# A change to a kernel

A Trainium2 kernel in Tile for eight cores. Each change is traced through the code before it is run; then its result is given, and at the end why.

## The inputs

From the reference program:

~~~python
D_MODEL = 1024
BATCH = 1
SEQ = 512
DEPTH = 1
N_ATTN_HEADS = 8
SUB_HEAD_DIM = 64
V_HEAD_DIM = 2 * SUB_HEAD_DIM
ATTN_WIDTH = N_ATTN_HEADS * V_HEAD_DIM
ROPE_THETA = 10000.0
Q_BLOCK = 128
LAMBDA_BASE = 0.8
LAMBDA_AMP = 0.6
LAMBDA_RATE = 0.3
LRU_WIDTH = 1024
LRU_BLOCKS = 8
LRU_BLOCK_DIM = LRU_WIDTH // LRU_BLOCKS
CONV_WIDTH = 4
CONV_PAD_LEFT = (CONV_WIDTH - 1) // 2
CONV_PAD_RIGHT = CONV_WIDTH - 1 - CONV_PAD_LEFT
LRU_C = 8.0
N_DIRECTIONS = 2
N_GATED_BRANCHES = 2
PROJ_WIDTH = 3 * ATTN_WIDTH + 2 * LRU_WIDTH + N_GATED_BRANCHES * D_MODEL
SPLIT_POINTS = (ATTN_WIDTH, 2 * ATTN_WIDTH, 3 * ATTN_WIDTH,
                3 * ATTN_WIDTH + LRU_WIDTH, 3 * ATTN_WIDTH + 2 * LRU_WIDTH)
N_GROUPS = 4
EXPERTS_PER_GROUP = 4
N_EXPERTS = N_GROUPS * EXPERTS_PER_GROUP
TOP_K_IN_GROUP = 2
EXPERT_HIDDEN = 512
TOKEN_BLOCK = 128
RMS_EPS = 1e-6
kernel_name = "hybrid_diffattn_rglru_hmoe_encoder"
~~~

The reference program's inputs, by name, type and shape, before any split over the cores:

~~~text
x: bfloat16 [1, 512, 1024]
norm1_gain: bfloat16 [1, 1024]
w_in: bfloat16 [1, 1024, 7168]
b_gates: bfloat16 [1, 2048]
q_norm_gain: bfloat16 [1, 64]
k_norm_gain: bfloat16 [1, 64]
lambda_q1: bfloat16 [1, 64]
lambda_k1: bfloat16 [1, 64]
lambda_q2: bfloat16 [1, 64]
lambda_k2: bfloat16 [1, 64]
attn_subln_gain: bfloat16 [1, 128]
w_attn_o: bfloat16 [1, 1024, 1024]
conv_w: bfloat16 [1, 4, 1024]
conv_b: bfloat16 [1, 1024]
lru_wa: bfloat16 [1, 2, 8, 128, 128]
lru_ba: bfloat16 [1, 2, 1024]
lru_wi: bfloat16 [1, 2, 8, 128, 128]
lru_bi: bfloat16 [1, 2, 1024]
lru_lambda: bfloat16 [1, 2, 1024]
w_lru_o: bfloat16 [1, 1024, 1024]
w_out: bfloat16 [1, 1024, 1024]
norm2_gain: bfloat16 [1, 1024]
w_group_router: bfloat16 [1, 1024, 4]
b_group_router: bfloat16 [1, 4]
w_expert_router: bfloat16 [1, 1024, 16]
b_expert_router: bfloat16 [1, 16]
w_expert_gate: bfloat16 [1, 16, 1024, 512]
w_expert_up: bfloat16 [1, 16, 1024, 512]
w_expert_down: bfloat16 [1, 16, 512, 1024]
~~~

## The kernel

This version passes the check below. Parts that the changes do not touch are left out, as marked.

~~~python
import math
import numpy as np
import concourse.bass as bass
from concourse import mybir
F32 = mybir.dt.float32
F16 = mybir.dt.float16
BF = mybir.dt.bfloat16
I32 = mybir.dt.int32
ACT = mybir.ActivationFunctionType
ALU = mybir.AluOpType
AX = mybir.AxisListType
CORES = ("core_a", "core_b", "hbm")
# ... lines 13 to 18 stand in the diff
        "lru_wa": (None, None, CORES, None, None),
        "lru_wi": (None, None, CORES, None, None),
        "lru_ba": (None, None, CORES),
        "lru_bi": (None, None, CORES),
        "lru_lambda": (None, None, CORES),
        "conv_w": (None, None, CORES),
        "conv_b": (None, CORES),
        "w_expert_gate": (None, None, None, ("core_b", "hbm")),
        "w_expert_up": (None, None, None, ("core_b", "hbm")),
        "w_expert_down": (None, None, ("core_b", "hbm"), None),
    }
def _tables():
    pos = np.arange(S, dtype=np.float32)
    inv = (10000.0 ** (-np.arange(0, 64, 2, dtype=np.float32) / 64)).astype(np.float32)
    ang = pos[:, None] * inv[None, :]
    cs = np.stack([np.cos(ang), np.sin(ang)]).astype(np.float32)
    return np.ascontiguousarray(cs.reshape(2, 4, 128, 32).transpose(2, 0, 1, 3))
def kernel(tc, ins, outs):
    nc = tc.nc
    V, A, P, T = nc.vector, nc.scalar, nc.gpsimd, nc.tensor
    out = outs[0]
# ... lines 40 to 46 stand in the diff
        def ps(dt=F32):
            return pp.tile([128, 512 if dt == F32 else 1024], dt, tag="ps", name="ps")
        pid = nc.sync.partition_id()
        vr1 = fp.tile([8, 128], BF, name="vr1")
        nc.scalar.dma_start(out=vr1[:], in_=ins["norm1_gain"][0].rearrange("(a b) -> a b", b=128))
        x_sb = fp.tile([128, 4, D], BF, tag="A8", name="x_sb")
        xin = ins["x"][0].rearrange("(t p) d -> p t d", p=128)
        for t in range(4):
            nc.sync.dma_start(out=x_sb[:, t, :], in_=xin[:, t, :])
        w_in = ins["w_in"][0]
        wq = fp.tile([128, 8, 8, 128], BF, tag="W", name="wq")
        def load_w(j):
            nc.sync.dma_start(
                out=wq[:, :, j, :],
                in_=w_in[:, bass.ds(pid * 128 + j * 1024, 128)].rearrange("(k p) n -> p k n", p=128),
            )
        id32 = sb.tile([128, 128], F32, name="id32")
        P.memset(id32[:], 0.0)
        P.affine_select(out=id32[:], in_=id32[:], compare_op=ALU.not_equal, fill=1.0, base=0, pattern=[[-1, 128]], channel_multiplier=1)
        idb = sb.tile([128, 128], BF, name="idb")
        P.memset(idb[:], 0.0)
        P.affine_select(out=idb[:], in_=idb[:], compare_op=ALU.not_equal, fill=1.0, base=0, pattern=[[-1, 128]], channel_multiplier=1)
        vr = fp.tile([16, 128], BF, name="vr")
        V.memset(vr[:], 0.0)
        pidg = nc.gpsimd.partition_id()
        lam_in = fp.tile([128, 6, 64], BF, name="lam_in")
        for i, n in enumerate(("q_norm_gain", "k_norm_gain")):
            nc.gpsimd.dma_start(out=lam_in[:, 4 + i, :], in_=ins[n][0].partition_broadcast(128))
        nc.gpsimd.dma_start(out=vr[0:4, :], in_=ins["conv_w"][0])
        nc.gpsimd.dma_start(out=vr[4:5, :], in_=ins["conv_b"][:, :])
        nc.gpsimd.dma_start(out=vr[5:7, :], in_=ins["lru_ba"][0])
        nc.gpsimd.dma_start(out=vr[7:9, :], in_=ins["lru_bi"][0])
        nc.gpsimd.dma_start(out=vr[9:11, :], in_=ins["lru_lambda"][0])
        bg = ins["b_gates"][0].rearrange("(a c) -> a c", a=2)
        nc.gpsimd.dma_start(out=vr[11:13, :], in_=bg[:, bass.ds(pidg * 128, 128)])
        nc.gpsimd.dma_start(out=vr[13:14, :], in_=ins["attn_subln_gain"][:, :])
        load_w(0)
        load_w(1)
        load_w(2)
        tabs = fp.tile([128, 2, 4, 32], F32, name="tabs")
        nc.sync.dma_start(out=tabs[:], in_=nc.inline_tensor(_tables(), name="ropetab")[:])
        load_w(3)
        lw = fp.tile([128, 2, 2, 128], BF, name="lw")
        nc.sync.dma_start(out=lw[:, 0], in_=ins["lru_wa"][0, :, 0].rearrange("d i o -> i d o"))
        nc.sync.dma_start(out=lw[:, 1], in_=ins["lru_wi"][0, :, 0].rearrange("d i o -> i d o"))
        load_w(4)
        load_w(5)
        load_w(6)
        for i, n in enumerate(("lambda_q1", "lambda_k1", "lambda_q2", "lambda_k2")):
            nc.sync.dma_start(out=lam_in[:, i, :], in_=ins[n][0].partition_broadcast(128))
        br = sb.tile([64, 20], BF, name="br")
        nc.sync.dma_start(out=br[:, 0:4], in_=ins["b_group_router"][0].partition_broadcast(64))
        nc.sync.dma_start(out=br[:, 4:20], in_=ins["b_expert_router"][0].partition_broadcast(64))
        x_own = sb.tile([64, D], BF, name="x_own")
        nc.sync.dma_start(out=x_own[:], in_=ins["x"][0, bass.ds(pid * 64, 64), :])
        n2g = sb.tile([128, 8], BF, name="n2g")
        nc.sync.dma_start(out=n2g[:], in_=ins["norm2_gain"][0].rearrange("(p k) -> p k", k=8))
        wr = sb.tile([128, 8, 20], BF, name="wr")
        nc.sync.dma_start(out=wr[:, :, 0:4], in_=ins["w_group_router"][0].rearrange("(p k) n -> p k n", k=8))
        nc.sync.dma_start(out=wr[:, :, 4:20], in_=ins["w_expert_router"][0].rearrange("(p k) n -> p k n", k=8))
        w_ao = sb.tile([128, 8, D], BF, name="w_ao")
        w_lo = sb.tile([128, 8, D], BF, name="w_lo")
        w_ou = sb.tile([128, 8, 8, 128], BF, name="w_ou")
# ... lines 110 to 113 left out
        wg = sb.tile([128, 8, 8, 128], BF, name="wg")
        wu = sb.tile([128, 8, 8, 128], BF, name="wu")
# ... lines 116 to 120 left out
        id16 = sb.tile([128, 128], F16, name="id16")
        V.tensor_copy(id16[:], id32[:])
        ones = sb.tile([128, 128], F32, name="ones")
        V.memset(ones[:], 1.0)
# ... lines 125 to 128 left out
        def rsqrt(dst, a, scale):
            pr = a.shape[0]
            A.activation(dst, a, ACT.Ln, bias=eps_t[:pr], scale=scale)
            A.activation(dst, dst, ACT.Exp, scale=-0.5)
        def newton(y, a, scale):
            pr, n = a.shape
            g = wk.tile([128, 4], F32, tag="nwg", name="nwg")[:pr, :n]
            t = wk.tile([128, 4], F32, tag="nwt", name="nwt")[:pr, :n]
            V.tensor_scalar(g, a, -0.5 * scale, -0.5 * EPS, ALU.mult, ALU.add)
            V.tensor_tensor(t, y, y, ALU.mult)
            V.tensor_tensor(t, t, g, ALU.mult)
            V.scalar_tensor_tensor(y, t, 1.5, y, ALU.add, ALU.mult)
        pv = ps(BF)
        T.transpose(pv[:, 0:8], vr1[:], idb[0:8, 0:8])
# ... lines 143 to 145 left out
        for t in range(4):
            if t < 2:
                junk = wk.tile([128, D], BF, tag="f", bufs=5, name="junk")
                A.activation(junk[:], x_sb[:, t, :], ACT.Square, accum_out=ss[:, t : t + 1])
            else:
                junk2 = wk.tile([128, D], BF, tag="f", bufs=5, name="junk2")
                V.scalar_tensor_tensor(junk2[:], x_sb[:, t, :], 1.0, x_sb[:, t, :], ALU.mult, ALU.mult, accum_out=ss[:, t : t + 1])
        xh = fp.tile([128, 8, S], F16, name="xh")
        xl = fp.tile([128, 8, S], F16, tag="B8", name="xl")
        for k in range(8):
            p = ps(BF)
            for t in range(4):
                T.transpose(p[:, t * 128 : t * 128 + 128], x_sb[:, t, k * 128 : k * 128 + 128], idb[:])
            A.activation(xh[:, k, :], p[:, 0:512], ACT.Copy, scale=vg[:, k : k + 1])
            V.scalar_tensor_tensor(xl[:, k, :], p[:, 0:512], vg[:, k : k + 1], xh[:, k, :], ALU.mult, ALU.subtract)
        rx = fp.tile([128, 4], F32, name="rx")
        rsqrt(rx[:], ss[:], 1.0 / D)
        newton(rx[:], ss[:], 1.0 / D)
        def proj_qk(t):
            p = ps()
            for k in range(8):
                for h, src in enumerate((xh, xl)):
                    T.matmul(p[:, 0:256], lhsT=src[:, k, t * 128 : t * 128 + 128], rhs=wq[:, k, 0:2, :].rearrange("p a b -> p (a b)"), start=(k == 0 and h == 0), stop=(k == 7 and h == 1))
            return p
        def proj_T(j):
            p = ps()
            for k in range(8):
                T.matmul(p[:], lhsT=wq[:, k, j, :], rhs=xh[:, k, :], start=(k == 0), stop=(k == 7))
            return p
        dg = fp.tile([128, 4, 128], F32, name="dg")
        for t in range(4):
            P.tensor_scalar(dg[:, t, :], id32[:], rx[:, t : t + 1], None, ALU.mult)
# ... lines 178 to 180 left out
        P.tensor_scalar(gq[:, 0], lam_in[:, 4, :].rearrange("p (a b) -> p a b", a=2), 0.125, None, ALU.mult)
        P.tensor_copy(gq[:, 1], lam_in[:, 5, :].rearrange("p (a b) -> p a b", a=2))
        gqn = fp.tile([128, 2, 32], F32, name="gqn")
        P.tensor_scalar(gqn[:], gq[:, :, 1, :], -1.0, None, ALU.mult)
        for i in range(2):
            for h in range(2):
                P.tensor_tensor(ta[:, :, i, h, :], tabs[:, 0], gq[:, i, h, :].unsqueeze(1).to_broadcast([128, 4, 32]), ALU.mult)
                g = gq[:, i, 0, :] if h else gqn[:, i, :]
                P.tensor_tensor(tb[:, :, i, h, :], tabs[:, 1], g.unsqueeze(1).to_broadcast([128, 4, 32]), ALU.mult)
        vh = fp.tile([128, 4, 128], F16, name="vh")
        vl = fp.tile([128, 4, 128], F16, name="vl")
        ms = fp.tile([128, 4, 4], F32, name="ms")
        q0 = fp.tile([128, 4, 4, 64], F32, name="q0")
        QS = fp.tile([128, 4, 6, 128], F16, name="QS")
        def rope(t, p):
            A.activation(q0[:, t].rearrange("p a b -> p (a b)"), p[:, 0:256], ACT.Copy, scale=rx[:, t : t + 1])
            sq = wk.tile([128, 4, 64], F32, name="sq")
            V.tensor_tensor(sq[:], q0[:, t], q0[:, t], ALU.mult)
            V.tensor_reduce(ms[:, t, :], sq[:], AX.X, ALU.add)
            fr = wk.tile([128, 4], F32, name="fr")
            rsqrt(fr[:], ms[:, t, :], 1.0 / 64)
            newton(fr[:], ms[:, t, :], 1.0 / 64)
            qt = q0[:, t]
            V.tensor_tensor(qt, qt, fr[:].unsqueeze(2).to_broadcast([128, 4, 64]), ALU.mult)
            qv = qt.rearrange("p (i c) d -> p i c d", i=2)
            m1 = wk.tile([128, 2, 2, 64], F32, name="m1")
            m2 = wk.tile([128, 2, 2, 64], F32, name="m2")
            for h in range(2):
                for i in range(2):
                    P.tensor_tensor(m2[:, i, :, 32 * h : 32 * h + 32], qv[:, i, :, 32 - 32 * h : 64 - 32 * h], tb[:, t, i, h, :].unsqueeze(1).to_broadcast([128, 2, 32]), ALU.mult)
            V.tensor_tensor(m1[:], qv, ta[:, t].rearrange("p i a b -> p i (a b)").unsqueeze(2).to_broadcast([128, 2, 2, 64]), ALU.mult)
            V.tensor_tensor(m1[:], m1[:], m2[:], ALU.add)
            A.copy(QS[:, t, 0:2, 0:64], m1[:, 0])
            for c in range(2):
                A.copy(QS[:, t, 2 + c, :].rearrange("p (a b) -> p a b", a=2), m1[:, 1, c, :].unsqueeze(1).to_broadcast([128, 2, 64]))
            V.tensor_tensor(QS[:, t, 0:2, 64:128], m1[:, 0], QS[:, t, 0:2, 0:64], ALU.subtract)
            V.tensor_tensor(QS[:, t, 4:6, 0:64], m1[:, 1], QS[:, t, 2:4, 0:64], ALU.subtract)
            P.tensor_copy(QS[:, t, 4:6, 64:128], QS[:, t, 4:6, 0:64])
        rope(0, proj_qk(0))
        rope(1, proj_qk(1))
        pR = ps()
        T.matmul(pR[:], lhsT=ones[:], rhs=dg[:].rearrange("p a b -> p (a b)"), start=True, stop=True)
        R = fp.tile([128, S], F32, name="R")
        A.copy(R[:], pR[:])
        pv2 = ps(BF)
        T.transpose(pv2[:, 0:16], vr[:], idb[0:16, 0:16])
        vc = fp.tile([128, 16], F32, name="vc")
        V.tensor_copy(vc[:], pv2[:, 0:16])
        cd = fp.tile([128, 4, 128], BF, name="cd")
        for j in range(4):
            P.tensor_scalar(cd[:, j, :], idb[:], vc[:, j : j + 1], None, ALU.mult)
# ... lines 232 to 237 left out
        V.tensor_reduce(ls[:], lp[:], AX.X, ALU.add)
        le = fp.tile([128, 2], F32, name="le")
        A.activation(le[:], ls[:], ACT.Exp)
# ... lines 241 to 245 left out
        A.activation(sp[:], al[:], ACT.Exp)
        A.activation(sp[:], sp[:], ACT.Ln, bias=1.0)
        V.scalar_tensor_tensor(sp[:], nl[:], 0.0, sp[:], ALU.max, ALU.add)
# ... lines 249 to 254 left out
        V.scalar_tensor_tensor(nlam[:], le[:, 1:2], -lam_init, le[:, 0:1], ALU.add, ALU.subtract)
# ... lines 256 to 259 left out
        lx = fp.tile([128, S + 3], F16, name="lx")
        V.memset(lx[:, 0:1], 0.0)
        V.memset(lx[:, S + 1 : S + 3], 0.0)
        pl = proj_T(3)
        V.tensor_tensor(lx[:, 1 : S + 1], pl[:], R[:], ALU.mult)
        pvv = ps()
        for t in range(4):
            for k in range(8):
                for h, src in enumerate((xh, xl)):
                    T.matmul(pvv[:, t * 128 : t * 128 + 128], lhsT=src[:, k, t * 128 : t * 128 + 128], rhs=wq[:, k, 2, :], start=(k == 0 and h == 0), stop=(k == 7 and h == 1))
        for t in range(4):
            A.activation(vh[:, t, :], pvv[:, t * 128 : t * 128 + 128], ACT.Copy, scale=rx[:, t : t + 1])
            V.scalar_tensor_tensor(vl[:, t, :], pvv[:, t * 128 : t * 128 + 128], rx[:, t : t + 1], vh[:, t, :], ALU.mult, ALU.subtract)
        pg = proj_T(4)
        pc = ps()
        for j in range(4):
            T.matmul(pc[:], lhsT=cd[:, j, :], rhs=lx[:, j : j + S], start=(j == 0), stop=(j == 3))
        xr = fp.tile([128, S], F16, name="xr")
        A.activation(xr[:], pc[:], ACT.Identity, bias=vc[:, 4:5])
        gg = fp.tile([128, S], F32, name="gg")
        V.tensor_tensor(gg[:], pg[:], R[:], ALU.mult)
        pgate = [proj_T(5)]
        LA = fp.tile([128, 4, S], F32, tag="A8", name="LA")
        LB = fp.tile([128, 4, S], F32, tag="B8", name="LB")
        for d in range(2):
            pa = ps()
            T.matmul(pa[:], lhsT=lw[:, 0, d, :], rhs=xr[:], start=True, stop=True)
            pi = ps()
            T.matmul(pi[:], lhsT=lw[:, 1, d, :], rhs=xr[:], start=True, stop=True)
            tha = wk.tile([128, S], F32, tag="f", bufs=5, name="tha")
            A.activation(tha[:], pa[:], ACT.Tanh, bias=hb[:, d : d + 1], scale=0.5)
            thi = wk.tile([128, S], F32, tag="f", bufs=5, name="thi")
            A.activation(thi[:], pi[:], ACT.Tanh, bias=hb[:, 2 + d : 3 + d], scale=0.5)
            A.activation(LA[:, d], tha[:], ACT.Exp, bias=sp4n[:, d : d + 1], scale=sp4n[:, d : d + 1])
            A.activation(LB[:, d], tha[:], ACT.Tanh, bias=sp4[:, d : d + 1], scale=sp4[:, d : d + 1])
            a2 = wk.tile([128, S], F32, tag="f", bufs=5, name="a2")
            A.activation(a2[:], LA[:, d], ACT.Square)
            V.scalar_tensor_tensor(LB[:, d], a2[:], 1.0, LB[:, d], ALU.add, ALU.mult)
            V.scalar_tensor_tensor(LA[:, 2 + d], thi[:], 1.0, xr[:], ALU.add, ALU.mult)
        g2 = wk.tile([128, S], F32, tag="f", bufs=5, name="g2")
        P.tensor_tensor(g2[:], gg[:], gg[:], ALU.mult)
        P.tensor_scalar(g2[:], g2[:], 0.044715, 1.0, ALU.mult, ALU.add)
        P.tensor_tensor(g2[:], g2[:], gg[:], ALU.mult)
        A.activation(g2[:], g2[:], ACT.Tanh, scale=math.sqrt(2.0 / math.pi))
        V.scalar_tensor_tensor(gg[:], g2[:], 1.0, gg[:], ALU.add, ALU.mult)
        pgate.append(proj_T(6))
        ga = fp.tile([128, 8, 2, 64], F32, name="ga")
        for i in range(2):
            gt = wk.tile([128, S], F32, tag="f", bufs=5, name="gt")
            V.tensor_tensor(gt[:], pgate[i][:], R[:], ALU.mult)
            A.activation(gt[:], gt[:], ACT.Tanh, bias=hb[:, 6 + i : 7 + i], scale=0.5)
            P.tensor_scalar(ga[:, :, i, :], gt[:].rearrange("p (s f) -> p s f", s=8), 0.5, 0.5, ALU.mult, ALU.add)
        w_or = fp.tile([128, 8, D], BF, tag="W", name="w_or")
        src = ins["w_out"][0].rearrange("(k p) n -> p k n", p=128)
        for h in range(2):
            nc.sync.dma_start(out=w_or[:, 4 * h : 4 * h + 4], in_=src[:, 4 * h : 4 * h + 4])
        for h in range(4):
# ... lines 317 to 327 stand in the diff
        for i in range(6):
            p = ps(F16)
            for t in range(4):
                T.transpose(p[:, t * 128 : t * 128 + 128], QS[:, t, i, :], id16[:])
            (V.tensor_copy if i % 2 else A.copy)(QT[:, i, :], p[:, 0:512])
        pre = tc.keep_in_program_order(nc.scalar.preload_act_table_set("natural_log_exp_and_others"))
        order = ExitStack()
        order.enter_context(tc.issue_after(pre.ins))
        def scores(qt):
            es = []
            sm = wk.tile([128, 2], F32, tag="sm", bufs=3, name="sm")
            for c in range(2):
                p = ps()
                for h in range(2):
                    T.matmul(p[:], lhsT=QT[:, c, qt * 128 : qt * 128 + 128], rhs=QT[:, 2 + 2 * h + c, :], start=(h == 0), stop=(h == 1))
                nm = wk.tile([128, 1], F32, tag="nm", bufs=4, name="nm")
                V.tensor_reduce(nm[:], p[:], AX.X, ALU.max, negate=True)
                e = wk.tile([128, S], F16, tag="e", bufs=6, name="e")
                A.activation(e[:], p[:], ACT.Exp, bias=nm[:], accum_out=sm[:, c : c + 1])
                es.append(e)
            return es, sm
        sy = fp.tile([128, 8, 2, 64], F16, name="sy")
        yy = fp.tile([128, S], F16, name="yy")
        of = fp.tile([128, 4, 128], F32, name="of")
        mso = fp.tile([128, 4], F32, name="mso")
        ro = fp.tile([128, 4], F32, name="ro")
        poT = None
        def values(qt, es, sm):
            p = ps(F16)
            for c in range(2):
                for kb in range(4):
                    T.transpose(p[:, c * 512 + kb * 128 : c * 512 + kb * 128 + 128], es[c][:, kb * 128 : kb * 128 + 128], id16[:])
            PT = wk.tile([128, 8, 128], F16, tag="PT", bufs=2, name="PT")
            V.tensor_copy(PT[:, 0:4].rearrange("p a b -> p (a b)"), p[:, 0:512])
            A.copy(PT[:, 4:8].rearrange("p a b -> p (a b)"), p[:, 512:1024])
            rs = wk.tile([128, 2], F32, tag="rs", bufs=2, name="rs")
            V.reciprocal(rs[:], sm[:])
            V.tensor_tensor(rs[:, 1:2], rs[:, 1:2], nlam[:], ALU.mult)
            po = ps()
            for c in range(2):
                for kb in range(4):
                    for h, v in enumerate((vh, vl)):
                        T.matmul(po[:, c * 128 : c * 128 + 128], lhsT=PT[:, c * 4 + kb, :], rhs=v[:, kb, :], start=(kb == 0 and h == 0), stop=(kb == 3 and h == 1))
            o0 = wk.tile([128, 128], F32, tag="o0", bufs=2, name="o0")
            A.activation(o0[:], po[:, 0:128], ACT.Copy, scale=rs[:, 0:1])
            V.scalar_tensor_tensor(of[:, qt, :], po[:, 128:256], rs[:, 1:2], o0[:], ALU.mult, ALU.add)
            oq = wk.tile([128, 128], F32, tag="oq", bufs=2, name="oq")
            A.activation(oq[:], of[:, qt, :], ACT.Square, accum_out=mso[:, qt : qt + 1])
            rsqrt(ro[:, qt : qt + 1], mso[:, qt : qt + 1], 1.0 / 128)
            V.tensor_scalar(of[:, qt, :], of[:, qt, :], ro[:, qt : qt + 1], None, ALU.mult)
        def a2a(dst, src, **kw):
            with tc.collective(replica_groups=GROUPS, shared_outs=[dst], sems=1) as cc:
                (recv,) = cc.sems
                inc = cc.remote_dma_broadcast_einops(dst, src, remote_sem=recv, **kw)
                cc.wait_inc(recv, inc, acquire=[dst])
        gr = sb.tile([128, 8, 128], F32, name="gr")
        yr_ = sb.tile([128, 8, 64], F16, name="yr_")
        sr = sb.tile([128, 8, 2, 64], F16, name="sr")
        st_ = [scores(0), scores(1)]
        for d in range(2):
            A.activation(LB[:, d], LB[:, d], ACT.Ln, bias=tiny[:], scale=1.0)
            A.activation(LB[:, d], LB[:, d], ACT.Exp, scale=0.5)
            V.tensor_tensor(LA[:, 2 + d], LA[:, 2 + d], LB[:, d], ALU.mult)
            h, a_, u_ = LB[:, 2 + d], LA[:, d], LA[:, 2 + d]
            if d == 1:
                h, a_, u_ = h[:, ::-1], a_[:, ::-1], u_[:, ::-1]
            V.tensor_tensor_scan(h, a_, u_, 0.0, ALU.mult, ALU.add)
            values(d, *st_[d])
            st_.append(scores(2 + d))
        V.tensor_tensor(LB[:, 2], LB[:, 2], LB[:, 3], ALU.add)
        V.scalar_tensor_tensor(yy[:], LB[:, 2], 0.25, gg[:], ALU.mult, ALU.mult)
        a2a(gr[:], ga[:].rearrange("p s a f -> p s (a f)"), rearrange="R P S F -> S P R F")
        a2a(yr_[:], yy[:].rearrange("p (s f) -> p s f", s=8), rearrange="R P S F -> S P R F")
        values(2, *st_[2])
        values(3, *st_[3])
        poT = ps()
        for qt in range(4):
            T.transpose(poT[:, qt * 128 : qt * 128 + 128], of[:, qt, :], id32[:])
        poTv = poT[:].rearrange("p (s f) -> p s f", s=8)
        A.activation(sy[:, :, 0, :], poTv, ACT.Copy, scale=sg[:])
        V.scalar_tensor_tensor(sy[:, :, 1, :], poTv, sg[:], sy[:, :, 0, :], ALU.mult, ALU.subtract)
        a2a(sr[:].rearrange("p r h f -> p r (h f)"), sy[:].rearrange("p s h f -> p s (h f)"), rearrange="R P S F -> S P R F")
        order.close()
        front.close()
        sb = st.enter_context(tc.sbuf_pool(name="bp", bufs=1, reuse_waits="tile"))
        wk = st.enter_context(tc.sbuf_pool(name="wk2", bufs=2, reuse_waits="tile"))
        wd = sb.tile([128, 8, D], BF, name="wd")
        for h in range(2):
            V.tensor_copy(wd[0:1, 4 * h, 0:2], sr[0:1, 0, 1, 0:2])
# ... lines 417 to 422 stand in the diff
            T.transpose(p[:, j * 64 : j * 64 + 64], x_own[:].rearrange("t (p j) -> t j p", j=8)[:, j, :], idb[0:64, 0:64])
        A.copy(xT[:].rearrange("p a b -> p (a b)"), p[:, 0:512])
        n2 = sb.tile([128, 8], F32, name="n2")
        V.tensor_copy(n2[:], n2g[:])
        wrf = sb.tile([128, 8, 20], F32, name="wrf")
        V.tensor_tensor(wrf[:], wr[:], n2[:].unsqueeze(2).to_broadcast([128, 8, 20]), ALU.mult)
        brf = sb.tile([64, 20], F32, name="brf")
        V.tensor_copy(brf[:], br[:])
        pao = ps()
        plo = ps()
        for m in range(8):
            for r in range(8):
                T.matmul(plo[:, m * 64 : m * 64 + 64], lhsT=w_lo[:, r, m * 128 : m * 128 + 128], rhs=yr_[:, r, :], start=(r == 0), stop=(r == 7))
        mg = sb.tile([128, 8, 64], F32, name="mg")
        mg2 = sb.tile([128, 8, 64], F32, name="mg2")
        V.tensor_tensor(mg2[:], plo[:].rearrange("p (m f) -> p m f", m=8), gr[:, :, 64:128], ALU.mult)
        for m in range(8):
            for r in range(8):
                for h in range(2):
                    T.matmul(pao[:, m * 64 : m * 64 + 64], lhsT=w_ao[:, r, m * 128 : m * 128 + 128], rhs=sr[:, r, h, :], start=(r == 0 and h == 0), stop=(r == 7 and h == 1))
        V.tensor_tensor(mg[:], pao[:].rearrange("p (m f) -> p m f", m=8), gr[:, :, 0:64], ALU.mult)
        V.tensor_tensor(mg[:], mg[:], mg2[:], ALU.add)
        mh = sb.tile([128, 2, 8, 64], F16, name="mh")
        A.copy(mh[:, 0], mg[:])
        V.tensor_tensor(mh[:, 1], mg[:], mh[:, 0], ALU.subtract)
        px = ps()
        for j in range(8):
            for m in range(8):
                for h in range(2):
                    T.matmul(px[:, j * 64 : j * 64 + 64], lhsT=w_ou[:, m, j, :], rhs=mh[:, h, m, :], start=(m == 0 and h == 0), stop=(m == 7 and h == 1))
        x2 = sb.tile([128, 8, 64], F32, name="x2")
        V.tensor_tensor(x2[:].rearrange("p a b -> p (a b)"), px[:], xT[:].rearrange("p a b -> p (a b)"), ALU.add)
        plg = ps()
        for j in range(8):
            T.matmul(plg[0:64, 0:20], lhsT=x2[:, j, :], rhs=wrf[:, j, :], start=(j == 0), stop=(j == 7))
        x2q = sb.tile([128, 8, 64], F32, name="x2q")
        A.activation(x2q[:], x2[:], ACT.Square)
        x2g = sb.tile([128, 8, 64], F32, name="x2g")
        P.tensor_tensor(x2g[:], x2[:], n2[:].unsqueeze(2).to_broadcast([128, 8, 64]), ALU.mult)
        xqs = sb.tile([128, 64], F32, name="xqs")
# ... lines 463 to 482 stand in the diff
        gs = sb.tile([64, 1], F32, name="gs")
# ... lines 484 to 491 stand in the diff
        V.tensor_reduce(el[:], es[:].rearrange("p g e -> p e g"), AX.X, ALU.add)
        t1m = sb.tile([64, 1], F32, name="t1m")
        V.tensor_reduce(t1m[:], el[:], AX.X, ALU.max)
        k1 = sb.tile([64, 4], F32, name="k1")
        V.tensor_scalar(k1[:], el[:], t1m[:], None, ALU.is_equal)
        e2 = sb.tile([64, 4], F32, name="e2")
        V.scalar_tensor_tensor(e2[:], k1[:], -1e30, el[:], ALU.mult, ALU.add)
        t2m = sb.tile([64, 1], F32, name="t2m")
        V.tensor_reduce(t2m[:], e2[:], AX.X, ALU.max)
        k2 = sb.tile([64, 4], F32, name="k2")
        V.tensor_scalar(k2[:], e2[:], t2m[:], None, ALU.is_equal)
        dt = sb.tile([64, 1], F32, name="dt")
        V.tensor_tensor(dt[:], t2m[:], t1m[:], ALU.subtract)
        ex = sb.tile([64, 1], F32, name="ex")
        A.activation(ex[:], dt[:], ACT.Exp)
        w1 = sb.tile([64, 1], F32, name="w1")
        V.tensor_scalar(w1[:], ex[:], 1.0, None, ALU.add)
        V.reciprocal(w1[:], w1[:])
        V.tensor_tensor(w1[:], w1[:], gw[:], ALU.mult)
        w2 = sb.tile([64, 1], F32, name="w2")
# ... lines 512 to 563 stand in the diff
~~~

## The check

Each version is built for the chip and then run in the instruction-level simulator with its race detector on. The run must end, and the outputs must be finite and agree with the reference within bounds. A version can fail by a data race, a semaphore race, a deadlock, NaN or inf, wrong values, a read of memory that it has not written, or a refusal by the build. The simulator fills memory that was never written with NaN and refuses most reads of bytes that still belong to an earlier tile. Tile gives a tile its slot at its first write; tiles of one tag take their slots in the order in which the code first writes them, while other ready work may be reordered; a deadlock over slots is found when the kernel is built.

## Change 1, to the kernel above

~~~diff
--- before.py
+++ after.py
@@ -13,6 +13,10 @@
 GROUPS = [list(range(8))]
 EPS = 1e-6
 S = 512
+C = 192
+NS = 4 * C
+HS = NS // 2
+NT = NS // 128
 D = 1024
 def input_shard_spec():
     return {
@@ -40,7 +44,8 @@
     from contextlib import ExitStack
     with ExitStack() as st:
         sb = st.enter_context(tc.sbuf_pool(name="sb", bufs=1))
-        pp = st.enter_context(tc.psum_pool(name="pp", bufs=8))
+        psum = ExitStack()
+        pp = psum.enter_context(tc.psum_pool(name="pp", bufs=8))
         front = ExitStack()
         fp = front.enter_context(tc.sbuf_pool(name="fp", bufs=1))
         wk = front.enter_context(tc.sbuf_pool(name="wk", bufs=2))
@@ -317,11 +322,37 @@
             load_e(wg, "w_expert_gate", h)
         for h in range(4):
             load_e(wu, "w_expert_up", h)
-        selt = np.zeros((2, 16, 8, 128), np.float16)
-        for i in range(8):
-            selt[0, 2 * i, i] = selt[1, 2 * i + 1, i] = 0.5
-        sel = sb.tile([16, 8, 128], F16, name="sel")
+        selt = np.zeros((2, 4, 2, 128), np.float16)
+        for b in range(2):
+            for a in range(2):
+                selt[a, 2 * b + a, b] = 1.0
+        sel = sb.tile([4, 2, 128], F16, name="sel")
         nc.sync.dma_start(out=sel[:], in_=nc.inline_tensor(selt, name="seltab")[:][bass.ds(half, 1)].squeeze(0))
+        cols = np.zeros((128, 2, 128), np.float16)
+        for i in range(64):
+            for h in range(2):
+                cols[i, 0, h * 64 + i + 1 : h * 64 + 64] = 1.0
+                cols[i, 1, h * 64 + i] = 1.0
+        cst = sb.tile([128, 2, 128], F16, name="cst")
+        nc.sync.dma_start(out=cst[:], in_=nc.inline_tensor(cols, name="coltab")[:])
+        ldup, iidup = cst[0:64, 0, :], cst[0:64, 1, :]
+        ihalf = sb.tile([64, 2, 128], F16, name="ihalf")
+        V.memset(ihalf[:], 0.0)
+        for h in range(2):
+            V.tensor_copy(ihalf[:, h, 64 * h : 64 * h + 64], iidup[:, 0:64])
+        rows = np.zeros((1, 32), np.float16)
+        rows[0] = np.repeat(np.arange(4) * C, 8)
+        base16 = sb.tile([1, 32], F16, name="base16")
+        nc.sync.dma_start(out=base16[:], in_=nc.inline_tensor(rows, name="basetab")[:])
+        kp = np.ones((4, 8), np.float32)
+        kp[:, 0] = 0.0
+        keep = sb.tile([128, 32], F32, name="keep")
+        nc.sync.dma_start(out=keep[:], in_=nc.inline_tensor(kp.reshape(32), name="keeptab")[:].partition_broadcast(128))
+        tk = np.arange(512, dtype=np.float32).reshape(4, 128).T.copy()
+        tokid = sb.tile([128, 4], F32, name="tokid")
+        nc.sync.dma_start(out=tokid[:], in_=nc.inline_tensor(tk, name="toktab")[:])
+        ones16 = sb.tile([128, 128], F16, name="ones16")
+        V.memset(ones16[:], 1.0)
         for k in range(8):
             P.tensor_copy(w_ou[:, k], w_or[:, k].rearrange("p (d j) -> p j d", j=8))
         QT = fp.tile([128, 6, S], F16, name="QT")
@@ -417,6 +448,13 @@
         src = ins["w_expert_down"][0].rearrange("(i a) h d -> a h i d", a=2)
         for h in range(2):
             nc.sync.dma_start(out=wd[:, 4 * h : 4 * h + 4], in_=src[bass.ds(half, 1), :, 4 * h : 4 * h + 4].squeeze(0))
+        iota = sb.tile([128, NS], F16, name="iota")
+        nc.sync.dma_start(out=iota[:], in_=nc.inline_tensor(np.arange(NS, dtype=np.float16), name="iotab")[:].partition_broadcast(128))
+        sgt = np.zeros((4, 4, 128), np.float16)
+        for g in range(4):
+            sgt[g, g] = 1.0
+        selg = sb.tile([4, 4, 128], F16, name="selg")
+        nc.sync.dma_start(out=selg[:], in_=nc.inline_tensor(sgt, name="selgtab")[:])
         xT = sb.tile([128, 8, 64], F32, name="xT")
         p = ps(BF)
         for j in range(8):
@@ -463,20 +501,30 @@
         V.tensor_reduce(xqs[:], x2q[:].rearrange("p j f -> p f j"), AX.X, ALU.add)
         pn = ps()
         pn1 = ps()
+        T.matmul(pn1[0:64, 0:2], lhsT=xqs[:], rhs=ones[:, 0:2], start=True, stop=True)
         T.matmul(pn[:, 0:64], lhsT=ones[:], rhs=xqs[:], start=True, stop=True)
-        T.matmul(pn1[0:64, 0:2], lhsT=xqs[:], rhs=ones[:, 0:2], start=True, stop=True)
+        n1 = sb.tile([64, 1], F32, name="n1")
+        rsqrt(n1[:], pn1[0:64, 0:1], 1.0 / D)
         nr = sb.tile([128, 64], F32, name="nr")
         rsqrt(nr[:], pn[:, 0:64], 1.0 / D)
-        h2 = sb.tile([128, 8, 64], BF, name="h2")
-        V.tensor_tensor(h2[:], x2g[:], nr[:].unsqueeze(1).to_broadcast([128, 8, 64]), ALU.mult)
-        ha = sb.tile([128, 8, 8, 64], BF, name="ha")
-        a2a(ha[:].rearrange("p r k f -> p r (k f)"), h2[:].rearrange("p k f -> p (k f)"), repeat="R P F -> S P R F")
-        n1 = sb.tile([64, 1], F32, name="n1")
-        rsqrt(n1[:], pn1[0:64, 0:1], 1.0 / D)
         lg = sb.tile([64, 20], F32, name="lg")
         V.scalar_tensor_tensor(lg[:], plg[0:64, 0:20], n1[:], brf[:], ALU.mult, ALU.add)
         gmx = sb.tile([64, 1], F32, name="gmx")
         V.tensor_reduce(gmx[:], lg[:, 0:4], AX.X, ALU.max)
+        gm = sb.tile([64, 4], F32, name="gm")
+        V.tensor_scalar(gm[:], lg[:, 0:4], gmx[:], None, ALU.is_equal)
+        gmh = sb.tile([64, 4], F16, name="gmh")
+        V.tensor_copy(gmh[:], gm[:])
+        h2 = sb.tile([128, 8, 64], BF, name="h2")
+        V.tensor_tensor(h2[:], x2g[:], nr[:].unsqueeze(1).to_broadcast([128, 8, 64]), ALU.mult)
+        h2s = sb.tile([128, 8, 64], BF, name="h2s")
+        gma = sb.tile([64, 8, 4], F16, name="gma")
+        with tc.collective(replica_groups=GROUPS, shared_outs=[gma[:], h2s[:]], sems=2) as cc:
+            s0, s1 = cc.sems
+            i0 = cc.remote_dma_broadcast_einops(gma[:], gmh[:], remote_sem=s0, repeat="R P F -> S P R F")
+            i1 = cc.remote_dma_broadcast_einops(h2s[:], h2[:], remote_sem=s1, rearrange="R P S F -> S P R F")
+            cc.wait_inc(s0, i0, acquire=[gma[:]])
+            cc.wait_inc(s1, i1, acquire=[h2s[:]])
         ngm = sb.tile([64, 1], F32, name="ngm")
         V.tensor_scalar(ngm[:], gmx[:], -1.0, None, ALU.mult)
         ge = sb.tile([64, 4], F32, name="ge")
@@ -484,8 +532,6 @@
         A.activation(ge[:], lg[:, 0:4], ACT.Exp, bias=ngm[:], accum_out=gs[:])
         gw = sb.tile([64, 1], F32, name="gw")
         V.reciprocal(gw[:], gs[:])
-        gm = sb.tile([64, 4], F32, name="gm")
-        V.tensor_scalar(gm[:], lg[:, 0:4], gmx[:], None, ALU.is_equal)
         es = sb.tile([64, 4, 4], F32, name="es")
         V.tensor_tensor(es[:], lg[:, 4:20].rearrange("p (g e) -> p g e", g=4), gm[:].unsqueeze(2).to_broadcast([64, 4, 4]), ALU.mult)
         el = sb.tile([64, 4], F32, name="el")
@@ -512,52 +558,165 @@
         V.tensor_tensor(w2[:], w1[:], ex[:], ALU.mult)
         c4 = sb.tile([64, 4], F32, name="c4")
         V.tensor_scalar(c4[:], k1[:], w1[:], None, ALU.mult)
-        V.scalar_tensor_tensor(c4[:], k2[:], w2[:], c4[:], ALU.mult, ALU.add)
-        cw = sb.tile([64, 4, 4], F32, name="cw")
-        V.tensor_tensor(cw[:], c4[:].unsqueeze(1).to_broadcast([64, 4, 4]), gm[:].unsqueeze(2).to_broadcast([64, 4, 4]), ALU.mult)
-        pcw = ps()
-        T.transpose(pcw[0:16, 0:64], cw[:].rearrange("p a b -> p (a b)"), id32[0:64, 0:64])
-        cwt = sb.tile([16, 64], F16, name="cwt")
-        V.tensor_copy(cwt[:], pcw[0:16, 0:64])
-        cwa = sb.tile([16, 8, 64], F16, name="cwa")
-        a2a(cwa[:], cwt[:], repeat="R P F -> S P R F")
-        x2t = sb.tile([64, 128, 8], BF, name="x2t")
+        c4h = sb.tile([64, 4], F16, name="c4h")
+        V.scalar_tensor_tensor(c4h[:], k2[:], w2[:], c4[:], ALU.mult, ALU.add)
+        c4a = sb.tile([64, 8, 4], F16, name="c4a")
+        a2a(c4a[:], c4h[:], repeat="R P F -> S P R F")
+        x2t = sb.tile([64, 128, 8], F16, name="x2t")
         for h in range(2):
             p = ps()
             for j in range(4):
                 T.transpose(p[0:64, j * 128 : j * 128 + 128], x2[:, 4 * h + j, :], id32[:])
             A.copy(x2t[:, :, 4 * h : 4 * h + 4], p[0:64, :].rearrange("p (j d) -> p d j", j=4))
-        x2r = sb.tile([64, 8, 128], BF, name="x2r")
+        pk = ps()
+        pkr = pk[:, 0:96].rearrange("p (a g r) -> p a g r", a=3, g=4)
+        gmv = gma[:].rearrange("p r g -> p g r")
+        T.matmul(pk[:, 0:32], lhsT=ones16[0:1, :], rhs=base16[0:1, :], start=True, stop=False)
+        T.matmul(pk[:, 0:32], lhsT=ldup[:], rhs=gmv, start=False, stop=True)
+        T.matmul(pk[:, 32:64], lhsT=ones16[0:64, :], rhs=gmv, start=True, stop=True)
+        T.matmul(pk[:, 64:96], lhsT=iidup[:], rhs=gmv, start=True, stop=True)
+        incl = sb.tile([128, 4, 8], F32, name="incl")
+        V.tensor_tensor_scan(incl[:].rearrange("p g r -> p (g r)"), keep[:], pk[:, 32:64], 0.0, ALU.mult, ALU.add)
+        sl1 = sb.tile([128, 4, 8], F32, name="sl1")
+        V.tensor_tensor(sl1[:], incl[:], pkr[:, 1], ALU.subtract)
+        V.tensor_tensor(sl1[:], sl1[:], pkr[:, 0], ALU.add)
+        V.tensor_tensor(sl1[:], sl1[:], pkr[:, 2], ALU.mult)
+        mxg = sb.tile([128, 1], F32, name="mxg")
+        V.tensor_reduce(mxg[:], incl[:, :, 7], AX.X, ALU.max)
+        ov = sb.tile([128, 1], F32, name="ov")
+        V.tensor_scalar(ov[:], mxg[:], float(C), None, ALU.is_gt)
+        sl = sb.tile([128, 4], F32, name="sl")
+        for h in range(2):
+            V.tensor_reduce(sl[64 * h : 64 * h + 64, :], sl1[64 * h : 64 * h + 64].rearrange("p g (t h) -> p h t g", h=2)[:, h], AX.X, ALU.add)
+        dsl = sb.tile([128, 4], F32, name="dsl")
+        V.tensor_tensor(dsl[:], tokid[:], sl[:], ALU.subtract)
+        V.scalar_tensor_tensor(sl[:], dsl[:], ov[:], sl[:], ALU.mult, ALU.add)
+        Pm = sb.tile([128, 4, NS], F16, name="Pm")
+        for t in range(4):
+            V.tensor_scalar(Pm[:, t, :], iota[:], sl[:, t : t + 1], None, ALU.is_equal)
+        ri = sb.tile([1, 5], I32, name="ri")
+        V.tensor_scalar(ri[0:1, 0:4], incl[0:1, :, 7], 1.0, float(C), ALU.max, ALU.min)
+        V.tensor_copy(ri[0:1, 4:5], ov[0:1, :])
+        h2k = sb.tile([128, 4, 128], BF, name="h2k")
+        p = ps(BF)
+        for t in range(4):
+            T.transpose(p[:, t * 128 : t * 128 + 128], h2s[:, 2 * t : 2 * t + 2, :].rearrange("p r f -> p (r f)"), idb[:])
+        A.copy(h2k[:].rearrange("p a b -> p (a b)"), p[:, 0:512])
+        hso = sb.tile([128, NS], BF, name="hso")
+        for h in range(2):
+            p = ps()
+            for t in range(4):
+                T.matmul(p[:, 0:HS], lhsT=h2k[:, t, :], rhs=Pm[:, t, h * HS : h * HS + HS], start=(t == 0), stop=(t == 3))
+            (V.tensor_copy if h else A.copy)(hso[:, h * HS : h * HS + HS], p[:, 0:HS])
+        hs = sb.tile([128, 8, NS], BF, name="hs")
+        a2a(hs[:], hso[:], repeat="R P F -> S P R F")
+        x2r = sb.tile([64, 8, 128], F16, name="x2r")
         a2a(x2r[:], x2t[:].rearrange("p d j -> p (d j)").rearrange("p (s f) -> p s f", s=8), rearrange="R P S F -> S P R F")
-        hid = sb.tile([128, 8, S], BF, name="hid")
-        for q in range(8):
-            pgt, pup, pcb = ps(), ps(), ps()
-            for k in range(8):
-                T.matmul(pgt[:], lhsT=wg[:, q, k, :], rhs=ha[:, :, k, :], start=(k == 0), stop=(k == 7))
-            for k in range(8):
-                T.matmul(pup[:], lhsT=wu[:, q, k, :], rhs=ha[:, :, k, :], start=(k == 0), stop=(k == 7))
-            T.matmul(pcb[:], lhsT=sel[:, q, :], rhs=cwa[:].rearrange("p r f -> p (r f)"), start=True, stop=True)
-            th = wk.tile([128, S], F32, name="th")
-            A.activation(th[:], pgt[:], ACT.Tanh, scale=0.5)
-            V.scalar_tensor_tensor(th[:], th[:], 1.0, pgt[:], ALU.add, ALU.mult)
-            V.tensor_tensor(th[:], th[:], pup[:], ALU.mult)
-            V.tensor_tensor(hid[:, q, :], th[:], pcb[:], ALU.mult)
-        yt = sb.tile([128, 8, S], BF, name="yt")
-        for j in range(8):
+        p = ps()
+        T.matmul(p[:, 0:32], lhsT=iidup[:], rhs=c4a[:].rearrange("p r e -> p (r e)"), start=True, stop=True)
+        c4k = sb.tile([128, 4, 4], F16, name="c4k")
+        gmk = sb.tile([128, 4, 4], F16, name="gmk")
+        for h in range(2):
+            s_ = slice(64 * h, 64 * h + 64)
+            V.tensor_copy(c4k[s_], p[s_, 0:32].rearrange("p (t h e) -> p h t e", h=2, e=4)[:, h])
+            V.tensor_copy(gmk[s_], pkr[s_, 2].rearrange("p g (t h) -> p h t g", h=2)[:, h])
+        c4s = sb.tile([4, NS], F16, name="c4s")
+        cb = sb.tile([128, 2, NS], BF, name="cb")
+        for h in range(2):
+            s_ = slice(h * HS, h * HS + HS)
             p = ps()
+            for t in range(4):
+                T.matmul(p[0:4, 0:HS], lhsT=c4k[:, t, :], rhs=Pm[:, t, s_], start=(t == 0), stop=(t == 3))
+            A.copy(c4s[:, s_], p[0:4, 0:HS])
+            for b in range(2):
+                p = ps()
+                T.matmul(p[:, 0:HS], lhsT=sel[:, b, :], rhs=c4s[:, s_], start=True, stop=True)
+                V.tensor_copy(cb[:, b, s_], p[:, 0:HS])
+        PT = sb.tile([128, NT, S], F16, name="PT")
+        for u in range(NT):
+            p = ps(F16)
+            for t in range(4):
+                T.transpose(p[:, t * 128 : t * 128 + 128], Pm[:, t, u * 128 : u * 128 + 128], id16[:])
+            (A.copy if u % 2 else V.tensor_copy)(PT[:, u, :], p[:, 0:512])
+        psum.close()
+        pp = st.enter_context(tc.psum_pool(name="pp2", bufs=1, reuse_waits="tile"))
+        big = [pp.tile([128, 2, 512], F32, name=f"big{i}") for i in range(2)]
+        sm4 = [pp.tile([128, 512], F32, name=f"sm{i}") for i in range(4)]
+        for i in range(2):
+            V.memset(big[i][:], 0.0)
+        for i in range(4):
+            V.memset(sm4[i][:], 0.0)
+        wv = [T.value_load(ri[0:1, g : g + 1], min_val=1, max_val=C) for g in range(4)]
+        for g in range(4):
+            T.move_shape([T.shape_register(g)], [[(1, wv[g])]])
+        regs = [T.shape_register(g) for g in range(4)]
+        hid = sb.tile([128, 2, NS], BF, name="hid")
+        for b in range(2):
+            for w, d in ((wg, big[0]), (wu, big[1])):
+                for g in range(4):
+                    o_ = d[:, g // 2, (g % 2) * C : (g % 2) * C + C]
+                    for k in range(8):
+                        T.matmul(o_.shape_from_register(regs[g]), lhsT=w[:, 2 * g + b, k, :], rhs=hs[:, k, g * C : g * C + C].shape_from_register(regs[g]), start=(k == 0), stop=(k == 7))
+            for h in range(2):
+                s_ = slice(h * HS, h * HS + HS)
+                sg_ = wk.tile([128, HS], F32, tag="sg_", bufs=2, name="sg_")
+                A.activation(sg_[:], big[0][:, h, 0:HS], ACT.Silu)
+                uu = wk.tile([128, HS], F32, tag="uu", bufs=2, name="uu")
+                V.tensor_tensor(uu[:], big[1][:, h, 0:HS], cb[:, b, s_], ALU.mult)
+                V.tensor_tensor(hid[:, b, s_], sg_[:], uu[:], ALU.mult)
+        yt = [sb.tile([128, 8, HS], BF, name=f"yt{h}") for h in range(2)]
+        n = 0
+        for h in range(2):
+            for j in range(8):
+                y_ = sm4[n % 4]
+                for i in range(2):
+                    g = 2 * h + i
+                    for b in range(2):
+                        T.matmul(y_[:, i * C : i * C + C].shape_from_register(regs[g]), lhsT=wd[:, 2 * g + b, j * 128 : j * 128 + 128], rhs=hid[:, b, g * C : g * C + C].shape_from_register(regs[g]), start=(b == 0), stop=(b == 1))
+                (A.copy if n % 2 else V.tensor_copy)(yt[h][:, j, :], y_[:, 0:HS])
+                n += 1
+        ovr = nc.values_load(ri[0:1, 4:5], engines=[mybir.EngineType.PE, mybir.EngineType.Activation, mybir.EngineType.DVE], min_val=0, max_val=1)
+        hidf = sb.tile([128, 8, S], BF, name="hidf")
+        gmb = sb.tile([128, S], BF, name="gmb")
+        gms = sb.tile([4, S], F16, name="gms")
+        with tc.If(ovr > 0):
+            for t in range(4):
+                T.matmul(sm4[0][0:4, :], lhsT=gmk[:, t, :], rhs=Pm[:, t, 0:S], start=(t == 0), stop=(t == 3))
+            V.tensor_copy(gms[:], sm4[0][0:4, :])
             for q in range(8):
-                T.matmul(p[:], lhsT=wd[:, q, j * 128 : j * 128 + 128], rhs=hid[:, q, :], start=(q == 0), stop=(q == 7))
-            (V.tensor_copy if j % 2 else A.copy)(yt[:, j, :], p[:])
-        yr = sb.tile([128, S], BF, name="yr")
-        with tc.collective(replica_groups=GROUPS, shared_outs=[yr[:]], shared_ins=[yt[:]], sems=1) as cc:
-            (recv,) = cc.sems
-            inc = cc.remote_dma_broadcast_einops(yr[:], yt[:].rearrange("p s f -> p (s f)"), remote_sem=recv, reduce="R P (S F) -> S P F", op=ALU.add)
-            cc.wait_inc(recv, inc, acquire=[yr[:]], acquire_for_writing=[yt[:]])
-        ft = sb.tile([64, 8, 128], BF, name="ft")
-        p = ps(BF)
-        for r in range(8):
-            T.transpose(p[0:64, r * 128 : r * 128 + 128], yr[:, r * 64 : r * 64 + 64], idb[:])
-        V.tensor_tensor(ft[:].rearrange("p a b -> p (a b)"), p[0:64, :], x2r[:].rearrange("p a b -> p (a b)"), ALU.add)
-        fa = sb.tile([64, 8, 8, 128], BF, name="fa")
+                if q % 2 == 0:
+                    T.matmul(sm4[1][:], lhsT=selg[:, q // 2, :], rhs=gms[:], start=True, stop=True)
+                    V.tensor_copy(gmb[:], sm4[1][:])
+                for w, d in ((wg, big[0]), (wu, big[1])):
+                    for k in range(8):
+                        T.matmul(d[:, 0, :], lhsT=w[:, q, k, :], rhs=hs[:, k, 0:S], start=(k == 0), stop=(k == 7))
+                A.activation(hidf[:, q, :], big[0][:, 0, :], ACT.Silu)
+                V.tensor_tensor(hidf[:, q, :], big[1][:, 0, :], hidf[:, q, :], ALU.mult)
+                V.tensor_tensor(hidf[:, q, :], hidf[:, q, :], cb[:, q % 2, 0:S], ALU.mult)
+                V.tensor_tensor(hidf[:, q, :], hidf[:, q, :], gmb[:], ALU.mult)
+            for j in range(8):
+                y_ = sm4[2 + j % 2]
+                for q in range(8):
+                    T.matmul(y_[:], lhsT=wd[:, q, j * 128 : j * 128 + 128], rhs=hidf[:, q, :], start=(q == 0), stop=(q == 7))
+                V.tensor_copy(yt[0][:, j, :], y_[:, 0:HS])
+                V.tensor_copy(yt[1][:, j, 0 : S - HS], y_[:, HS:S])
+        ys = sb.tile([128, NT, 128], BF, name="ys")
+        for h in range(2):
+            yr = sb.tile([128, 8, HS], BF, name=f"yr{h}")
+            a2a(yr[:], yt[h][:], rearrange="R P S F -> S P R F")
+            for u in range(3):
+                for r in range(8):
+                    T.matmul(sm4[h][:, u * 128 : u * 128 + 128], lhsT=yr[:, r, u * 128 : u * 128 + 128], rhs=idb[:], start=(r == 0), stop=(r == 7))
+            V.tensor_copy(ys[:, 3 * h : 3 * h + 3, :].rearrange("p a b -> p (a b)"), sm4[h][:, 0:HS])
+        po = sm4[2]
+        for t in range(4):
+            o_ = po[:, t * 128 : t * 128 + 128]
+            for h in range(2):
+                T.matmul(o_, lhsT=ihalf[:, h, :], rhs=x2r[:, 2 * t + h, :], start=(h == 0), stop=False)
+            for u in range(NT):
+                T.matmul(o_, lhsT=PT[:, u, t * 128 : t * 128 + 128], rhs=ys[:, u, :], start=False, stop=(u == NT - 1))
+        ft = sb.tile([128, 4, 128], BF, name="ft")
+        V.tensor_copy(ft[:].rearrange("p a b -> p (a b)"), po[:])
+        fa = sb.tile([128, 4, 8, 128], BF, name="fa")
         a2a(fa[:], ft[:], repeat="R p t d -> S p t R d")
-        nc.sync.dma_start(out=out[0].rearrange("(t p) d -> p t d", p=64), in_=fa[:].rearrange("p t r d -> p t (r d)"))
+        nc.sync.dma_start(out=out[0].rearrange("(t p) d -> p t d", p=128), in_=fa[:].rearrange("p t r d -> p t (r d)"))
~~~

### Trace

**Step 1, the hunks.**
1. Constants `C`=192, `NS`=768, `HS`=384, `NT`=6.
2. `pp` moves to its own `ExitStack`, so its eight banks can be given back early.
3. `sel` shrinks to [4,2,128]; `cst`, `ihalf`, `base16`, `keep`, `tokid`, `ones16` join the first `sb`.
4. `iota` and `selg` join the second `sb`, pool `bp`.
5. The `pn1` matmul moves first; `gm`, `gmh` move up; one collective with two semaphores fills `gma` and `h2s`.
6. The old `gm` lines go.
7. The expert part becomes grouped: ranks, permutation `Pm`, gather, register-shaped matmuls in `pp2`, an `If` fallback, two `a2a` returns, and a scatter with `PT`.

**Step 2, hunk 3, indices.** `selt[a, 2 * b + a, b] = 1.0` picks row 2b+half. `wd` is loaded by "(i a) h d -> a h i d", so i is expert 2i+half, its group is i//2 and its place in the group is 2(i%2)+half. With i=2g+b the row is 2b+half, which matches. The old factor 0.5 belonged to the tanh form; `ACT.Silu` needs 1.0. `ihalf` is zeroed by `V.memset`, then gets identity blocks at columns 64h.

**Step 3, hunk 5.** `n1` reads `pn1[0:64, 0:1]` after its matmul. `gmh` is written by `V.tensor_copy` before the broadcast. Each receive has its own semaphore, `s0` for `gma` and `s1` for `h2s`, and each wait uses its own increment. Can one transfer's increments meet the other's wait? The two separate names close that. `h2` [128,8,64] under "R P S F -> S P R F" gives core S the slice d=8p+S for all tokens.

**Step 4, ranks.** `pk[:, 0:32]` takes base plus `ldup`, and later groups start in the same bank. A `first_mm` clears the bank's bits but not its data, as the Trainium skill's PSUM page says, and the first group is closed by then, so its sums stand. For i=0, `ldup` marks columns 1..63; for i=62, column 63; for i=63, none: a strict prefix. `keep` is 0 at r=0, so the scan restarts for each group. `incl` less `pkr[:, 1]` is the exclusive count; plus `pkr[:, 0]`, times the mask, it gives the slot. Each VectorE instruction here has one PSUM input. Token r·64+i sits at partition 64(r%2)+i, column t=r//2, as the "(t h)" split does. Slots up to 767 are exact in fp16.

**Step 5, gather.** `h2k` holds tokens on partitions; `hso` = `h2k`ᵀ·`Pm` in 384 columns, inside one bank. `hs[:, k]` then has d=8p+k, as the old `ha[:, :, k, :]` had. `c4k` and `gmk` use the same token layout. `pk` is read last by `gmk`; between its first write and that read come four more `ps` tiles, so eight slots are enough.

**Step 6, PSUM exchange.** `big` takes 2×2 banks and `sm4` four: eight, opened after `psum.close()`. No `ps()` call follows the close. All are zeroed first. For g=0 the output is columns 0..191 of bank 0, for g=1 columns 192..383 of bank 0, for g=3 columns 192..383 of bank 1. None crosses a bank. Could columns beyond the register count be unwritten? `V.memset(big[i][:], 0.0)` and its `sm4` twin close it. The counts do not change between b=0 and b=1, so those columns stay zero.

**Step 7, registers and If.** `ri` is written by VectorE on partition 0; columns 0..3 are clamped to 1..192, column 4 is 0 or 1. `wv` bounds agree. `ovr` is loaded on PE, Activation and DVE, the only engines used inside the block. In overflow, `sl` becomes `tokid`, so slots 0..511 are tokens, and `yt` is rewritten: 384 columns, then 128. Columns 128..383 of `yt[1]` hold earlier finite values, which meet zero rows of `PT`.

**Step 8, return.** `yr` holds eight ranks' partials for one 128-wide block of d; the identity matmul sums them into [slot, d]. u=0..2 gives `ys` 0..5 over the two halves. `po` groups for t=0..3 run one after another in one bank. The output "(t p) d" with p=128 gives token 128t+64h+i, in agreement with Step 4.

**Step 9, space in the front phase.** Hunk 3 frees 1536 bytes of `sel` and adds 512+512+64+128+32+256=1504. Growth is below zero, so the front phase is no worse than in the passing version.

**Step 10, space in the back phase.** Here growth is large. The printed tiles are added per partition, small ones padded to 32 bytes.
- First `sb`: five weights 81920; `gr` 4096, `yr_` 1024, `sr` 2048, `x_own` 2048; identities and `ones` 1536; `wr`, `br`, `n2g` 416; Step 9's tiles with `sel` 2016. Total 95104, without the hidden lines' small tiles.
- `bp` up to `c4a`: `wd` 16384, `iota` 1536, `selg` 1024, seven 2048-byte tiles 14336 (`xT`, `mg`, `mg2`, `mh`, `x2`, `x2q`, `x2g`), `wrf` 640, `h2` and `h2s` 2048, small ones about 1600. About 37568.
- After that: `x2t` 2048, rank tiles about 256, `Pm` 6144, `h2k` 1024, `hso` 1536, `hs` 12288, `x2r` 2048, `c4k` and `gmk` 64, `c4s` 1536, `cb` 3072, `PT` 6144, `hid` 3072, two `yt` 12288, `hidf` 8192, `gmb` and `gms` 2048, `ys` 1536, two `yr` 12288, `ft` 1024, `fa` 8192. About 84800.
- `wk2`: `sg_` and `uu`, two buffers of 1536 each: 6144.

The sum is about 95104+37500+84800+6144 = 223500 bytes.

**Step 11, against the limit.** The Trainium skill's SBUF page gives 224 KiB active and about 208 KiB usable after descriptor scratch: 212992 bytes. The excess is about 10.5 KB, beyond any padding error. Can tiles share? In `bp` each has its own name and `bufs=1`; `yt0`, `yt1`, `yr0`, `yr1` differ too, and tiles with fewer partitions still reserve their bytes on all 128. `reuse_waits="tile"` names waits on reuse and shows no sharing inside the pool. The passing back phase had only `ha`, `hid`, `yt` at 8 KiB each and `fa` at 16 KiB, so it gives no cover. The front phase, added the same way, comes to roughly 206 KiB, just under the same limit.

**Step 12, weighing.** Indices, flags, semaphores and bank use trace clean. The one fault found is space in `bp`, met when the build places the pools and certain on every schedule if 208 KiB holds. Were the scratch not reserved, the 218 KiB would fit, and the riskiest access would be the register-shaped matmul, closed by the memsets. The forecast is a refusal for lack of SBUF.

Verdict before the run: the build refuses it (chance of passing: 33 in 100).

### Result

The version was refused by the build.

~~~text
ValueError: Not enough space for pool "bp" with 119.625 kb per partition, max_allocated=0 in MemoryType.SB. There was 114.90625 kb per partition left
Pool allocated at kernel.py:498
~~~

## Trying a fix

Steps 10 and 11 found it: "bp" alone needs 119.625 kb where 114.90625 kb remains. Its own 4.71875 kb excess is not all, because `wk2` still needs 6144 bytes. Tiles with disjoint lives must share at least 10976 bytes through tags.

~~~diff
--- before.py
+++ after.py
@@ -456,5 +456,5 @@
         selg = sb.tile([4, 4, 128], F16, name="selg")
         nc.sync.dma_start(out=selg[:], in_=nc.inline_tensor(sgt, name="selgtab")[:])
-        xT = sb.tile([128, 8, 64], F32, name="xT")
+        xT = sb.tile([128, 8, 64], F32, tag="rc", name="xT")
         p = ps(BF)
         for j in range(8):
@@ -472,6 +472,6 @@
             for r in range(8):
                 T.matmul(plo[:, m * 64 : m * 64 + 64], lhsT=w_lo[:, r, m * 128 : m * 128 + 128], rhs=yr_[:, r, :], start=(r == 0), stop=(r == 7))
-        mg = sb.tile([128, 8, 64], F32, name="mg")
-        mg2 = sb.tile([128, 8, 64], F32, name="mg2")
+        mg = sb.tile([128, 8, 64], F32, tag="rb", name="mg")
+        mg2 = sb.tile([128, 8, 64], F32, tag="ra", name="mg2")
         V.tensor_tensor(mg2[:], plo[:].rearrange("p (m f) -> p m f", m=8), gr[:, :, 64:128], ALU.mult)
         for m in range(8):
@@ -481,5 +481,5 @@
         V.tensor_tensor(mg[:], pao[:].rearrange("p (m f) -> p m f", m=8), gr[:, :, 0:64], ALU.mult)
         V.tensor_tensor(mg[:], mg[:], mg2[:], ALU.add)
-        mh = sb.tile([128, 2, 8, 64], F16, name="mh")
+        mh = sb.tile([128, 2, 8, 64], F16, tag="ra", name="mh")
         A.copy(mh[:, 0], mg[:])
         V.tensor_tensor(mh[:, 1], mg[:], mh[:, 0], ALU.subtract)
@@ -489,12 +489,12 @@
                 for h in range(2):
                     T.matmul(px[:, j * 64 : j * 64 + 64], lhsT=w_ou[:, m, j, :], rhs=mh[:, h, m, :], start=(m == 0 and h == 0), stop=(m == 7 and h == 1))
-        x2 = sb.tile([128, 8, 64], F32, name="x2")
+        x2 = sb.tile([128, 8, 64], F32, tag="rb", name="x2")
         V.tensor_tensor(x2[:].rearrange("p a b -> p (a b)"), px[:], xT[:].rearrange("p a b -> p (a b)"), ALU.add)
         plg = ps()
         for j in range(8):
             T.matmul(plg[0:64, 0:20], lhsT=x2[:, j, :], rhs=wrf[:, j, :], start=(j == 0), stop=(j == 7))
-        x2q = sb.tile([128, 8, 64], F32, name="x2q")
+        x2q = sb.tile([128, 8, 64], F32, tag="ra", name="x2q")
         A.activation(x2q[:], x2[:], ACT.Square)
-        x2g = sb.tile([128, 8, 64], F32, name="x2g")
+        x2g = sb.tile([128, 8, 64], F32, tag="rc", name="x2g")
         P.tensor_tensor(x2g[:], x2[:], n2[:].unsqueeze(2).to_broadcast([128, 8, 64]), ALU.mult)
         xqs = sb.tile([128, 64], F32, name="xqs")
@@ -563,5 +563,5 @@
         c4a = sb.tile([64, 8, 4], F16, name="c4a")
         a2a(c4a[:], c4h[:], repeat="R P F -> S P R F")
-        x2t = sb.tile([64, 128, 8], F16, name="x2t")
+        x2t = sb.tile([64, 128, 8], F16, tag="ra", name="x2t")
         for h in range(2):
             p = ps()
@@ -598,5 +598,5 @@
         V.tensor_scalar(ri[0:1, 0:4], incl[0:1, :, 7], 1.0, float(C), ALU.max, ALU.min)
         V.tensor_copy(ri[0:1, 4:5], ov[0:1, :])
-        h2k = sb.tile([128, 4, 128], BF, name="h2k")
+        h2k = sb.tile([128, 4, 128], BF, tag="rd", name="h2k")
         p = ps(BF)
         for t in range(4):
@@ -621,5 +621,5 @@
             V.tensor_copy(c4k[s_], p[s_, 0:32].rearrange("p (t h e) -> p h t e", h=2, e=4)[:, h])
             V.tensor_copy(gmk[s_], pkr[s_, 2].rearrange("p g (t h) -> p h t g", h=2)[:, h])
-        c4s = sb.tile([4, NS], F16, name="c4s")
+        c4s = sb.tile([4, NS], F16, tag="re", name="c4s")
         cb = sb.tile([128, 2, NS], BF, name="cb")
         for h in range(2):
@@ -701,5 +701,5 @@
                 V.tensor_copy(yt[0][:, j, :], y_[:, 0:HS])
                 V.tensor_copy(yt[1][:, j, 0 : S - HS], y_[:, HS:S])
-        ys = sb.tile([128, NT, 128], BF, name="ys")
+        ys = sb.tile([128, NT, 128], BF, tag="re", name="ys")
         for h in range(2):
             yr = sb.tile([128, 8, HS], BF, name=f"yr{h}")
@@ -716,5 +716,5 @@
             for u in range(NT):
                 T.matmul(o_, lhsT=PT[:, u, t * 128 : t * 128 + 128], rhs=ys[:, u, :], start=False, stop=(u == NT - 1))
-        ft = sb.tile([128, 4, 128], BF, name="ft")
+        ft = sb.tile([128, 4, 128], BF, tag="rd", name="ft")
         V.tensor_copy(ft[:].rearrange("p a b -> p (a b)"), po[:])
         fa = sb.tile([128, 4, 8, 128], BF, name="fa")
~~~

The tags save five times 2048, plus 1024 and 1536, 12800 bytes in all. `bp` falls to 107.125 kb, and with 6 kb of `wk2` it leaves about 1.78 kb. Every earlier tile of a tag has its last use before the next one's first write, so no slot cycle arises, and no receive buffer is shared. The main risk is a fault that the refusal hid, in the register-shaped matmuls, the `If` or the collectives. Chance of passing: 62 in 100.

The patched version passed the check.

The run confirms that the tags let the build place every pool and that the version passes; it was not run on a chip. The patch cures the fault for the check, with no part of the change given up. It does not test whether `wk2` had to fit in the same 114.90625 kb, so the 10976 bytes are likely, not shown. One overlap goes: `x2t` must now wait for the reduction of `x2q`.

## Why change 1 failed

The deciding rule is the message's per-partition limit: with `bufs=1`, a tile under its own name keeps its bytes for the whole pool, while tiles of one `tag` share a slot sized to the largest. That follows from the kernel's own use of tags and from the run. Before the change the pool held far fewer large tiles: `hs`, `Pm`, `PT`, `hidf` and the two `yr` tiles came with it.

On a chip. The build refuses this version, so no program exists and nothing reaches a chip.

The trace in hindsight. Steps 10 and 11 decided it, by the real cause. Recounted, the printed tiles of `bp` come to exactly 122496 bytes: 35968 for `wd`, `iota`, `selg`, the seven 2048-byte tiles, `wrf`, `h2` and `h2s`; 1568 small ones; 84960 from `x2t` to `fa`. Step 10's "rank tiles about 256" is false: `incl` and `sl1` are 128 each, and `mxg`, `ov`, `sl`, `dsl` and `ri` 32 each, 416 in all. Step 11's "had only `ha`, `hid`, `yt` at 8 KiB each and `fa` at 16 KiB" is false: `wd` (16384), `x2t`, `x2r` and `cwa` were there too. Step 11's 10.5 KB counts `wk2`; for `bp` alone the excess is 4832.

Step 6's "so those columns stay zero" holds for `big` only: `sm4[n % 4]` serves groups 0 and 1 and then groups 2 and 3, so beyond a smaller count it keeps old values, which are finite and meet zero rows of `PT`. Step 1's "`gm`, `gmh` move up" is wrong for `gmh`, which is new.

Steps 10 and 11 rest partly on left-out lines: "without the hidden lines' small tiles" for `sb`, and the front phase's "roughly 206 KiB", which is not added up. The message makes it likely that the scratch is reserved: with 117664 left after the first `sb`, 208 KiB would make `sb` 95328, against 95104 printed, while 224 KiB would make it 111712.

To carry over. When a change adds many tiles with their own names to a `bufs=1` pool, add up the whole pool in padded bytes, with the pools open beside it, and compare the sum with what the still-open pools leave per partition.
